# A change to a kernel

A Trainium2 kernel in Tile. Each change is traced through the code before it is run; then its result is given, and at the end why.

## The inputs

From the reference program:

~~~python
D_MODEL = 1024
BATCH = 1
SEQ = 256
DEPTH = 1
N_META = 16
CHUNK = 128
Q_BLOCK = 128
PAD = CHUNK - N_META
D_SSD = 2 * D_MODEL
SSD_HEAD_DIM = 64
H_SSD = D_SSD // SSD_HEAD_DIM
SSD_GROUPS = 4
D_STATE = 128
CONV_K = 4
CONV_DIM = D_SSD + 2 * SSD_GROUPS * D_STATE
H_ATT = 16
ATT_HEAD_DIM = 64
D_ATT = H_ATT * ATT_HEAD_DIM
N_COLS = D_SSD + CONV_DIM + H_SSD + D_ATT + 3 * D_ATT + H_ATT + 2 * D_MODEL
EPS = 1e-6
DEPTH_2 = 2
CONV_CH = 512
N_HEADS = 8
HEAD_DIM = 64
ATTN_CH = N_HEADS * HEAD_DIM
D_MIX = CONV_CH + ATTN_CH
D_IN = 2 * CONV_CH + 3 * ATTN_CH
CONV_K_2 = 31
GRID_W = 64
WIN_R = 8
WIN_C = 16
Q_CB = 16
N_CB = GRID_W // Q_CB
BAND_C = Q_CB + WIN_C
D_FF = 2816
N_EXPERTS = 8
TOP_K = 2
D_FF_EXPERT = 3584
MOE_BLK = 128
N_DENSE = (DEPTH_2 + 1) // 2
N_MOE = DEPTH_2 // 2
D_PLE = 256
LN_EPS = 1e-5
DEEPNORM_ALPHA = (2.0 * DEPTH_2) ** 0.25
DEEPNORM_BETA = (8.0 * DEPTH_2) ** -0.25
_drawn_inputs = setup_inputs
def setup_inputs(seed=0):
    out = dict(first_inputs(seed))
    for name, value in second_inputs(seed + 1).items():
        if name != "x":
            out[name + "_2"] = value
    return out
def setup_inputs(seed=0):
    import zlib
    import numpy as np
    out = dict(_drawn_inputs(seed))
    spreads = {}
    factors = {'b_in_2': 5.729,
     'conv_b_2': 5.953,
     'conv_ln_g_2': 7.331,
     'conv_ln_b_2': 14.11,
     'rpb_2': 64.0,
     'ple_gate_b_2': 25.535,
     'b_out_2': 3.403}
    for name, (base, spread) in spreads.items():
        noise = np.random.default_rng([zlib.crc32(name.encode()), seed]).standard_normal(out[name].shape)
        drawn = base * np.exp(spread * noise) if base else spread * noise
        out[name] = __import__('jax').numpy.asarray(drawn.astype(out[name].dtype))
    for name, factor in factors.items():
        out[name] = (out[name] * factor).astype(out[name].dtype)
    return out
~~~

## The kernel

This version passes the check below. Parts that the changes do not touch are left out, as marked.

~~~python
from contextlib import ExitStack
import numpy as np
import concourse.bass as bass
import concourse.tile as tile
from concourse import mybir
F32 = mybir.dt.float32
F32R = mybir.dt.float32r
BF16 = mybir.dt.bfloat16
I32 = mybir.dt.int32
AF = mybir.ActivationFunctionType
OP = mybir.AluOpType
AX = mybir.AxisListType
PSUM = bass.MemoryType.PSUM
P = 128
D = 1024
NT = 2
KD = 8
META = 16
TALL = META + NT * P
# ... lines 20 to 30 left out
NE = 8
FE = 3584
NJ = FE // 512
# ... lines 34 to 49 left out
def _stream1(w_in, w_ps, w_pa, w_out):
# ... lines 51 to 65 left out
    for j in range(4):
        u += _cols(w_in[:, O_G + D + 256 * j:O_G + D + 256 * (j + 1)])
# ... lines 68 to 70 left out
def _stream_mix(w, wo, pw, pg):
    u = _rows(pw, D)
# ... lines 73 to 87 left out
def _stream_moe(w1, w3, w2):
    out = np.empty((NE, 6 * NJ, P, UNIT), np.float32)
    for e in range(NE):
        for j in range(NJ):
            c = slice(512 * j, 512 * j + 512)
# ... lines 93 to 95 left out
def _consts():
    i = np.arange(P)
    ident = np.eye(P)
# ... lines 99 to 105 left out
    return np.concatenate([ident, tri, stri, caus, sgn, iota, less], 1).astype(np.float32)
_, C_TRI, C_STRI, C_CAUS, C_SGN, C_IOTA, C_LESS = 0, 128, 256, 384, 512, 513, 641
# ... lines 108 to 118 left out
def _host(i):
# ... lines 120 to 122 left out
    a["x"] = g["x"].reshape(NT, P, D)
# ... lines 124 to 138 left out
    for l in range(2):
# ... lines 140 to 142 left out
        a["cols2"].append(np.concatenate(
            [_per_part(g["b_in_2"][l])] + [_per_part(g["conv_w_2"][l][t]) for t in range(31)]
            + [_per_part(g[n][l]) for n in ("conv_b_2", "conv_ln_g_2", "conv_ln_b_2")], 1))
        a["rows2"].append(np.stack([g[n][l] for n in ("b_out_2", "ln1_g_2", "ln1_b_2", "ple_gate_b_2",
                                                     "ln2_g_2", "ln2_b_2")]))
        t = np.pad(g["rpb_2"][l], ((0, 0), (0, 0), (0, 1)), constant_values=NEG)[:, dr, dc].reshape(4, 2, NT, P, NT * P)
        a["rpb"].append(t.transpose(0, 3, 1, 2, 4).reshape(4, P, 1024))
        a["pT"].append(_kt(np.ascontiguousarray(g["p_2"][l, 0].T)))
# ... lines 151 to 153 left out
    a["wm"] = _stream_moe(g["moe_w1_2"][0], g["moe_w3_2"][0], g["moe_w2_2"][0])
    a["wr"] = np.concatenate([_flat(_kt(g["w_router_2"][0])), _per_part(g["ln2_g_2"][1]), _per_part(g["ln2_b_2"][1])], 1)
    return a
R_PRE, R_SSD, R_POST, R_AL = 0, 1024, 3072, 4096
def _steps(order):
    return [(e, order[:i].count(e)) for i, e in enumerate(order)]
def _moe_order(steps):
    out = []
    for i in range(len(steps) + 1):
        if i < len(steps):
            out += [(steps[i][0], 6 * steps[i][1] + t) for t in ((0, 2, 1, 3) if steps[i][0] in TURNS else range(4))]
        if i:
# ... lines 166 to 172 stand in the diff
FIXED = [e for e, _ in _moe_order(STEPS)].index(4)
class Unit:
    def __init__(self, raw, parts, width):
        self.raw = raw.rearrange("p (k c) -> p k c", c=width)
        self.parts = [[t.rearrange("p (k c) -> p k c", c=width) for t in p] for p in parts]
        self.n = UNIT // width
    def __call__(self, k, c=slice(None)):
        i, k = divmod(k, self.n // len(self.parts))
        return [t[:, k, c] for t in self.parts[i]]
class Kern:
    def __init__(self, tc, ctx, A, nring=(4, 3)):
# ... lines 184 to 190 left out
        self.ps = ctx.enter_context(tc.tile_pool(name="ps", bufs=1, space=PSUM))
        self.hold = ctx.enter_context(ExitStack())
        self.x1 = self.hold.enter_context(tc.tile_pool(name="hold", bufs=1, side="right")).tile([P, NT, D], F32, name="ha")
# ... lines 194 to 197 left out
        if "wm" in A:
            self.srcs += [(A["wm"][0, u], e in WIDE) for e, u in _moe_order(STEPS)[:FIXED]]
    def load_ident(self):
        self.cst = self.const.tile([P, N_CONST], F32, name="cst")
        self.nc.scalar.dma_start(self.cst[:, :P], self.A["consts"][:, :P])
        self.ident = self.cst[:, :P]
    def load_consts(self):
# ... lines 205 to 212 left out
        nc.vector.tensor_copy(self.identb, self.ident)
        self.nidentb = self.const.tile([P, P], BF16, name="nidentb")
        nc.vector.tensor_scalar(self.nidentb, self.ident, -1.0, None, op0=OP.mult)
# ... lines 216 to 219 left out
    def bank(self, shape, name):
        return self.ps.tile(shape, F32, name=name, bufs=2 if name == "tp" else 3)
    def prepare(self, src, split=True):
        nc = self.nc
        raw = self.next_of(self.raws).tile([P, UNIT], F32, name="raw")
        nc.sync.dma_start(raw, src)
        out, w = [], UNIT // HALVES
        for i in range(HALVES if split else 0):
# ... lines 228 to 231 left out
            nc.scalar.copy(hi, x)
            nc.vector.tensor_sub(lo, x, hi.bitcast(F32))
            out.append((hi, lo))
        return raw, out
    def next_of(self, pools):
        pools.append(pools.pop(0))
        return pools[-1]
    def rows_unit(self, width):
        while self.srcs and len(self.ready) <= self.ahead:
            self.ready.append(self.prepare(*self.srcs.pop(0)))
        return Unit(*self.ready.pop(0), width)
# ... lines 243 to 249 left out
    def f_out(self, out, w, c, x, t0, t1):
        n = w.n
        for k in range(n):
            if w.parts:
                self.mm3(out, *w(k, slice(c, c + P)),
# ... lines 255 to 257 left out
    def t_out(self, outs, w, k0, x, t0, kall):
        n = w.n
        for tb in range(NT):
            for k in range(n):
                kk = k0 + k
                s = slice(t0 + tb * P, t0 + (tb + 1) * P)
                self.mm3(outs[tb], x[0][:, kk, s], x[1][:, kk, s], *w(k),
                         kk == 0, kk == kall - 1)
    def t_jobs(self, jobs, x, t0=0):
        for tb in range(NT):
            s = slice(t0 + tb * P, t0 + (tb + 1) * P)
            for outs, w, ks in jobs:
                for k, kk, start, stop in ks:
                    if w.parts:
                        self.mm3(outs[tb], x[0][:, kk, s], x[1][:, kk, s], *w(k), start, stop)
                    else:
                        self.nc.tensor.matmul(outs[tb], x[2][:, kk, s], w.raw[:, k], start=start, stop=stop)
    def split(self, hi, lo, src):
        self.nc.scalar.copy(hi, src)
# ... lines 277 to 296 left out
    def row(self, pool, src, off, n, name, bufs=None, eng=None):
# ... lines 298 to 311 left out
    def first_block(self):
        tc, nc, A = self.tc, self.nc, self.A
        with ExitStack() as ctx:
            ph = ctx.enter_context(tc.tile_pool(name="b1", bufs=1))
            u = (ph.tile([P, KD, TALL], F32R, name="uhi"), ph.tile([P, KD, TALL], F32R, name="ulo"))
# ... lines 317 to 324 left out
            with tc.tile_pool(name="ssd", bufs=1, side="right") as sp:
                af = self.x1.rearrange("p a b -> p (a b)").rearrange("p (k t) -> p k t", t=NT * P)
                with tc.tile_pool(name="att", bufs=1) as ap:
                    for g in range(5):
                        new = self.b1_qkv(ap, g, u) if g < 4 else self.b1_xbc(sp, 0, u)
                        if g:
                            self.b1_att(ap, g - 1, *old, af)
                        old = new
# ... lines 333 to 338 left out
                for g in range(4):
# ... lines 340 to 343 left out
                    self.b1_ssd(sp, g, parts.pop(g), zw, y)
            self.rowp = self.hold.enter_context(tc.tile_pool(name="rows", bufs=1, side="right"))
# ... lines 346 to 348 left out
            with tc.tile_pool(name="mrg", bufs=1, side="right") as mp:
                return self.b1_merge(mp, yp, u, y, af, p1)
    def b1_gate(self, j, half, u, dst):
        w = self.cols_unit()
        for e in range(2):
            m = 8 * half + 2 * j + e
            acc = self.bank([P, NT * P], "acc")
            self.f_out(acc, w, e * P, u, META, TALL)
            self.nc.scalar.activation(dst[e], acc, AF.Tanh, scale=0.5, bias=self.hgb[:, m:m + 1])
    def b1_norm(self, u, others):
        tc, nc, A = self.tc, self.nc, self.A
        with tc.tile_pool(name="nrm", bufs=1, side="right") as pool:
            xs = []
            self.load_ident()
            xm = pool.tile([META, D], F32, name="xm")
            for tb in range(NT):
                x = pool.tile([P, D], F32, name=f"x{tb}")
                nc.sync.dma_start(x, A["x"][tb])
                xs.append((x, P, META + tb * P))
                if tb == 0:
                    g = self.row(pool, A["rows1"], R_PRE, D, "gpre", eng=nc.sync)
                    nc.sync.dma_start(xm, A["meta"])
                    xs.append((xm, META, 0))
            others()
            self.load_consts()
            for x, n, c0 in xs:
                xn = pool.tile([P, D], F32, name="xn", bufs=3)[:n]
# ... lines 376 to 384 left out
    def b1_dt(self, sc, rp, u, raw, al):
# ... lines 386 to 392 left out
        with tc.tile_pool(name="dt", bufs=1, side="right") as pool:
# ... lines 394 to 419 left out
            for c, (a, b) in enumerate(cks):
                nc.tensor.transpose(tp[:b - a, c, :], x[:, a:b], self.ident[:N, :N])
            nc.vector.tensor_copy(spt[:META, 0], tp[:META, 0])
            nc.vector.tensor_copy(spt[:, 1:], tp[:, 1:])
        adt = rp.tile([P, 3, 32], F32, name="adt")
        nc.vector.tensor_mul(adt[:META, 0], spt[:META, 0, :32], abc[:META])
        nc.vector.tensor_mul(adt[:, 1:], spt[:, 1:, :32], abc[:, None, :].to_broadcast([P, 2, 32]))
        sm = self.bank([P, 8, 32], "sm")
        mm = nc.tensor.matmul
        tri, ones, M = self.tri, self.ones, META
# ... lines 430 to 472 left out
        self.rnck = self.dram.tile([16, TALL], F32, name="rnck")
        for src, dst, n, ck in ((nckn, self.rnck, 16, cks),
                                (acs[:, 1:], self.racs, 32, ((0, P), (P, 2 * P)))):
            tp = self.bank([P, TALL], "tp")
            for c, (a, b) in enumerate(ck):
                nc.tensor.transpose(tp[:n, a:b], src[:b - a, c], self.ident[:b - a, :b - a])
            t = rp.tile([32, TALL], F32, name="rows", bufs=2)[:n, :ck[-1][1]]
            nc.vector.tensor_copy(t, tp[:n, :ck[-1][1]])
            nc.scalar.dma_start(dst, t)
    def conv_tile(self, sp, ps, m, out):
        nc, c = self.nc, self.cols1
        w = [c[:, 25 + 24 * t + m:26 + 24 * t + m] for t in range(4)]
        acc = sp.tile([P, TALL], F32, name="cacc", bufs=2)
        nc.scalar.activation(acc, ps, AF.Identity, bias=c[:, 1 + m:2 + m], scale=w[3])
        for d in (1, 2, 3):
            nc.vector.scalar_tensor_tensor(acc[:, d:], ps[:, :TALL - d], w[3 - d], acc[:, d:],
                                           op0=OP.mult, op1=OP.add)
        th = sp.tile([P, TALL], F32, name="cth", bufs=1)
        nc.scalar.activation(th, acc, AF.Tanh, scale=0.5)
        nc.vector.scalar_tensor_tensor(out, th, 1.0, acc, op0=OP.add, op1=OP.mult)
    def b1_xbc(self, sp, g, u):
        nc = self.nc
        cks = ((0, META), (META, META + P), (META + P, TALL))
        bc = sp.tile([P, 2, TALL], F32, name="bc", bufs=2)
        w = self.cols_unit()
        for j in range(2):
            acc = self.bank([P, TALL], "acc")
            self.f_out(acc, w, j * P, u, 0, TALL)
            self.conv_tile(sp, acc, 16 + 4 * j + g, bc[:, j])
        bt = sp.tile([P, 2, P], F32, name="bt", bufs=2)
        tp = self.bank([P, 4, P], "tp")
        nc.tensor.transpose(tp[:META, 0, :], bc[:, 0, :META], self.ident)
        nc.tensor.transpose(tp[:, 1, :], bc[:, 0, META:META + P], self.ident)
        nc.scalar.copy(bt[:META, 0], tp[:META, 0])
        nc.scalar.copy(bt[:, 1], tp[:, 1])
        xf = []
        for j in range(4):
            if j % 2 == 0:
                w = self.cols_unit()
            acc = self.bank([P, TALL], "acc")
            self.f_out(acc, w, (j % 2) * P, u, 0, TALL)
            x = sp.tile([P, TALL], F32, name="xf", bufs=4)
            self.conv_tile(sp, acc, 4 * g + j, x)
            xf.append(x)
        xt = sp.tile([P, 3, 512], F32, name="xt", bufs=2)
        for c, (a, b) in enumerate(cks):
            n = b - a
            tp = self.bank([P, 4, P], "tp")
            for j in range(4):
                nc.tensor.transpose(tp[:n, j, :], xf[j][:, a:b], self.ident)
            nc.scalar.copy(xt[:n, c], tp[:n].rearrange("p a b -> p (a b)"))
        return bc, bt, xt
    def b1_z(self, sp, g, u):
# ... lines 526 to 528 left out
        for k0 in (0, 4):
            w = self.rows_unit(512)
            self.t_out(zp, w, k0, u, META, KD)
        for tb in range(NT):
# ... lines 533 to 535 left out
    def b1_ssd(self, sp, g, parts, zw, y):
        nc, A, s = self.nc, self.A, self.s
        bc, bt, xt = parts
        cks = ((0, META), (META, META + P), (META + P, TALL))
        gn = self.row(sp, A["rows1"], R_SSD + 512 * g, 512, "gn", bufs=1)
        hs = slice(8 * g, 8 * g + 8)
        def hb(t, n=P):
            return t[:n, hs][:, :, None].to_broadcast([n, 8, 64])
# ... lines 544 to 547 left out
        nc.vector.tensor_mul(v8(xw[:META]), v8(xt[:META, 0]), hb(s["dd"][:, 0], META))
        st = self.bank([P, 512], "sm")
        nc.tensor.matmul(st, bt[:META, 0], xw[:META], start=True, stop=True)
        nc.scalar.copy(h[0], st)
# ... lines 552 to 557 left out
        for c in (1, 2):
# ... lines 559 to 586 left out
            for j in range(4):
                nc.tensor.transpose(tp[:, j], yt[:, j * P:(j + 1) * P], self.ident)
            tt = slice((c - 1) * P, c * P)
            self.split(y[0][:, 4 * g:4 * g + 4, tt], y[1][:, 4 * g:4 * g + 4, tt], tp)
    def b1_qkv(self, ap, g, u):
        nc = self.nc
        cks = ((0, META), (META, META + P), (META + P, TALL))
# ... lines 594 to 596 left out
        k = ap.tile([P, 2, TALL], F32, name="k", bufs=2)
        v = ap.tile([P, 2, TALL], F32, name="v", bufs=1)
        vt = ap.tile([P, 3, 256], F32, name="vt", bufs=2)
        z = ap.tile([P, 2, NT * P], F32, name="z", bufs=2)
        for dst, t0 in ((q, META), (k, 0), (v, 0)):
            w = self.cols_unit()
            for j in range(2):
                acc = self.bank([P, TALL], "acc")[:, t0:]
                self.f_out(acc, w, j * P, u, t0, TALL)
                if dst is q:
                    for e in range(2):
                        r = slice(64 * e, 64 * e + 64)
                        nc.scalar.activation(q[r, j, e], acc[r], AF.Copy, scale=-0.125)
                else:
                    nc.scalar.copy(dst[:, j], acc)
        for c, (s0, s1) in enumerate(cks):
            n = s1 - s0
            tp = self.bank([P, 2, P], "tp")
            for j in range(2):
                nc.tensor.transpose(tp[:n, j, :], v[:, j, s0:s1], self.ident)
            nc.scalar.copy(vt[:n, c], tp[:n].rearrange("p a b -> p (a b)"))
        w = self.cols_unit()
        for j in range(2):
            acc = self.bank([P, TALL], "acc")[:, META:]
            self.f_out(acc, w, j * P, u, META, TALL)
            nc.scalar.activation(z[:, j], acc, AF.Tanh, scale=0.5)
            nc.vector.scalar_tensor_tensor(z[:, j], z[:, j], 1.0, acc, op0=OP.add, op1=OP.mult)
# ... lines 624 to 656 stand in the diff
        if hd == 0:
            self.ck = ap.tile([P, 4, TALL], F32, name="ck", bufs=CKB)
            nc.scalar.dma_start(self.ck, self.all_rows(self.rnck, 4 * g, 4, 0, TALL))
        ck = self.ck[:, hd]
        out = []
        for tb in range(NT):
            n = META + (tb + 1) * P
# ... lines 664 to 670 stand in the diff
            sm = self.small.tile([P, 1], F32, name="smx", bufs=4)
            nc.scalar.activation(L, L, AF.Exp, bias=mx, scale=-1.0, accum_out=sm)
            nc.vector.reciprocal(sm, sm)
            nc.vector.tensor_scalar(L, L, sm, None, op0=OP.mult)
            out.append(L)
        return out
    def b1_merge(self, mp, yp, u, y, af, p1):
        tc, nc, A = self.tc, self.nc, self.A
        T = NT * P
        a = self.transposed()
        self.split(a[0], a[1], af)
        mhi = mp.tile([P, KD, T], F32R, name="mhi")
# ... lines 683 to 702 left out
        outs = [[self.ps.tile([P, 512], F32, name="sm" if c * tb else "acc", bufs=3) for tb in range(NT)]
                for c in range(2)]
        gp = self.row(yp, A["rows1"], R_POST, D, "ylo", eng=nc.sync)
        xr = yp.tile([P, NT, D], F32, name="p1")
        for tb in range(NT):
# ... lines 708 to 710 left out
        for some in ([(0, 0)], [(0, 4), (1, 0), (1, 4)]):
            self.t_jobs([(outs[c], self.rows_unit(512), [(k, k0 + k, k0 + k == 0, k0 + k == KD - 1) for k in range(4)])
                         for c, k0 in some], (mhi, mlo))
        for tb in range(NT):
            for c in range(2):
                cc = slice(512 * c, 512 * c + 512)
                nc.scalar.activation(scr, outs[c][tb], AF.Square, accum_out=ss[:, tb, c:c + 1])
                nc.vector.tensor_mul(self.x1[:, tb, cc], outs[c][tb], gp[:, cc])
        g, b = self.rowk(A["rows_in"], 0), self.rowk(A["rows_in"], D)
        hT = self.transposed()
        with tc.high_priority():
            for tb in range(NT):
                v = self.small.tile([P, 1], F32, name="ssv")
                nc.vector.tensor_add(v, ss[:, tb, 0:1], ss[:, tb, 1:2])
                nc.vector.tensor_scalar(v, v, 1.0 / D, EPS, op0=OP.mult, op1=OP.add)
                r = self.rstd(v)
                x1 = self.x1[:, tb]
                for c in range(2):
                    cc = slice(512 * c, 512 * c + 512)
# ... lines 730 to 733 left out
    def layer_norm(self, x, out, g, b, n=D, eps=LN_EPS):
# ... lines 735 to 747 left out
        for j in range(k):
            c = slice(512 * j, 512 * j + 512)
            nc.vector.scalar_tensor_tensor(out[:, c], x[:, c], mv[:, 0:1], g[:, c], op0=OP.subtract, op1=OP.mult)
            nc.vector.scalar_tensor_tensor(out[:, c], out[:, c], r, b[:, c], op0=OP.mult, op1=OP.add)
    def to_f(self, h, tb, hT):
        for q in range(2):
            tp = self.bank([P, 4, P], "tp")
            for k in range(4):
                self.nc.tensor.transpose(tp[:, k], h[:, (4 * q + k) * P:(4 * q + k + 1) * P], self.ident)
            hi, lo, whole = (t[:, 4 * q:4 * q + 4, tb * P:tb * P + P] for t in hT)
            self.nc.scalar.copy(whole, tp)
            self.split(hi, lo, tp)
    def rowk(self, src, off, name="row"):
        return self.row(self.rowp, src, off, D, "row", bufs=2)
    def second_block(self, hT, out):
        tc, nc = self.tc, self.nc
        keep = self.ctx.enter_context(tc.tile_pool(name="keep2", bufs=1))
        h, other = self.x1, keep.tile([P, NT, D], F32, name="hb")
# ... lines 766 to 777 left out
        for tb in range(NT):
            nc.sync.dma_start(out[tb], other[:, tb])
    def ple_load(self, l):
        T = NT * P
# ... lines 782 to 785 left out
    def ple_prod(self, l):
        phi, plo = self.p
        self.pw = self.hp.tile([P, NT, D], F32, name="pw")
        w = self.rows_unit(D)
        for tb in range(NT):
            for c in range(2):
                acc = self.bank([P, 512], "acc")
                for kk in range(2):
                    s = slice(tb * P, tb * P + P)
                    cc = slice(512 * c, 512 * c + 512)
                    self.mm3(acc, phi[:, kk, s], plo[:, kk, s], *w(kk, cc), kk == 0, kk == 1)
                self.nc.scalar.copy(self.pw[:, tb, 512 * c:512 * c + 512], acc)
        if l == 0:
            self.ple_load(1)
        else:
            self.pb = [self.row(self.hp, self.A["rows2"], (6 * l + 3) * D + 512 * c, 512, n)
                       for c, n in enumerate(("pT", "phi"))]
    def transposed(self):
        return tuple(self.hp.tile([P, KD, NT * P], F32 if n == "hh" else F32R, name=n) for n in ("hhi", "hlo", "hh"))
    def mix(self, l, h, hT, h1):
        tc, nc, A = self.tc, self.nc, self.A
        T = NT * P
        self.ple_prod(l)
        with ExitStack() as ctx:
            mp = ctx.enter_context(tc.tile_pool(name="mix", bufs=1, side="right"))
            cl = mp.tile([P, 156], F32, name="cols2")
            nc.scalar.dma_start(cl, A["cols2"][l])
            rows = [self.rowk(A["rows2"], (6 * l + j) * D) for j in range(3)]
# ... lines 814 to 839 left out
            def logits(hd):
                Ls.append(self.nb_logits(mp, hd, q, k, A["rpb"][l]))
            for j in range(2):
                for dst, c0 in ((q, 8), (k, 12)):
                    w = self.cols_unit()
                    for e in range(2):
# ... lines 846 to 848 left out
                        if dst is q:
                            for d in range(2):
                                h64 = slice(64 * d, 64 * d + 64)
# ... lines 852 to 860 left out
            for k0 in (0, 4):
                w = self.rows_unit(512)
                self.t_out(vp, w, k0, hT, 0, KD)
            for tb in range(NT):
                nc.scalar.copy(v[:, tb], vp[tb])
            cat = (mp.tile([P, KD, T], F32R, name="cathi"), mp.tile([P, KD, T], F32R, name="catlo"))
            for hd in range(8):
                if hd + 2 < 8:
                    logits(hd + 2)
                self.nb_out(mp, hd, Ls.pop(0), v, cl, cat)
# ... lines 871 to 881 left out
            for tb in range(NT):
                nc.vector.scalar_tensor_tensor(r[:, tb], h[:, tb], ALPHA, rows[0], op0=OP.mult, op1=OP.add)
            cn = mp.tile([P, NT, 512], F32, name="q")
            for tb in range(NT):
                tp = self.bank([P, 4, P], "sm")
                for m in range(4):
                    nc.tensor.transpose(tp[:, m], cv[:, m, tb * P:tb * P + P], self.ident)
                self.layer_norm(tp.rearrange("p a b -> p (a b)"), cn[:, tb], None, None, n=512)
            for m in range(4):
                tp = self.bank([P, T], "sm")
                for tb in range(NT):
                    nc.tensor.transpose(tp[:, tb * P:tb * P + P], cn[:, tb, m * P:m * P + P], self.ident)
# ... lines 894 to 901 left out
            outs = [[self.ps.tile([P, 512], F32, name="sm" if c * tb else "acc", bufs=3) for tb in range(NT)]
                    for c in range(2)]
            for k0 in (4, 0):
                self.t_jobs([(outs[c], self.rows_unit(512), [(k, k0 + k, k0 + k == 4, k0 + k == 3) for k in range(4)])
                             for c in range(2)], cat)
            nT = self.transposed()
            with tc.high_priority():
                for tb in range(NT):
                    for c in range(2):
                        cc = slice(512 * c, 512 * c + 512)
                        nc.vector.tensor_add(r[:, tb, cc], r[:, tb, cc], outs[c][tb])
                    self.layer_norm(r[:, tb], h1[:, tb], rows[1], rows[2])
                    self.to_f(h1[:, tb], tb, nT)
            return nT
    def nb_logits(self, mp, hd, q, k, rpb):
        nc = self.nc
        T = NT * P
        m, e = divmod(hd, 2)
# ... lines 920 to 923 left out
        for tb in range(NT):
            sp = self.bank([P, T], "acc")
            nc.tensor.matmul(sp, q[:, m, e, tb * P:tb * P + P], k[:, m], start=True, stop=True)
            L = mp.tile([P, T], F32, name="L", bufs=6)
            mx = self.small.tile([P, 1], F32, name="mx", bufs=4)
            nc.vector.tensor_tensor_reduce(out=L, in0=sp, in1=self.rb[:, e, tb], scale=1.0, scalar=-3e38,
                                           op0=OP.add, op1=OP.max, accum_out=mx)
            nc.vector.tensor_scalar(mx, mx, -1.0, None, op0=OP.mult)
            sm = self.small.tile([P, 1], F32, name="smx", bufs=4)
            nc.scalar.activation(L, L, AF.Exp, bias=mx, accum_out=sm)
            nc.vector.reciprocal(sm, sm)
            nc.scalar.activation(L, L, AF.Copy, scale=sm)
            out.append(L)
        return out
    def nb_out(self, mp, hd, L, v, cl, cat):
        nc = self.nc
        T = NT * P
# ... lines 941 to 956 stand in the diff
                                           op0=OP.add, op1=OP.subtract)
    def ple(self, h, hT, r, pb, pgs):
        nc, A = self.nc, self.A
        for c in range(2):
            outs = [self.bank([P, 512], "acc") for _ in range(NT)]
            self.t_jobs([(outs, self.rows_unit(512), [(k, k0 + k, k0 + k == 0, k0 + k == KD - 1) for k in range(4)])
                         for k0 in (0, 4)], hT)
            cc = slice(512 * c, 512 * c + 512)
            for tb in range(NT):
                t = pgs[:, tb]
                nc.vector.tensor_add(t, outs[tb], pb[c])
# ... lines 968 to 971 left out
    def dense(self, l, h, hT, h2):
        tc, nc, A = self.tc, self.nc, self.A
        T = NT * P
        with ExitStack() as ctx:
            fp = ctx.enter_context(tc.tile_pool(name="ffn", bufs=1, side="right"))
            r = h
            pb = self.rowk(A["rows2"], (6 * l + 3) * D)
            self.ple(h, hT, r, [pb[:, :512], pb[:, 512:]], fp.tile([P, NT, 512], F32, name="ghi"))
            g2 = self.rowk(A["rows2"], (6 * l + 4) * D)
            b2 = self.rowk(A["rows2"], (6 * l + 5) * D)
# ... lines 982 to 996 left out
            outs = [[self.ps.tile([P, 512], F32, name="sm" if c * tb else "acc", bufs=3) for tb in range(NT)]
                    for c in range(2)]
            for i, n in ((0, 8), (8, 8), (16, 8), (24, 8), (32, 12)):
                jobs = []
                for j in range(i, i + n, 4):
                    w = self.rows_unit(512)
                    for q in range(4):
                        c, k = divmod(j + q, KF)
                        jobs.append((outs[c], w, [(q, k, k == 0, k == KF - 1)]))
                self.t_jobs(jobs, (ghi, glo))
            nT = self.transposed()
            with tc.high_priority():
                for tb in range(NT):
                    for c in range(2):
                        cc = slice(512 * c, 512 * c + 512)
                        nc.vector.tensor_add(r[:, tb, cc], r[:, tb, cc], outs[c][tb])
# ... lines 1013 to 1015 left out
    def moe(self, l, h, hT, out):
        tc, nc, A = self.tc, self.nc, self.A
        mm = nc.tensor.matmul
        with ExitStack() as ctx:
            raw2 = ctx.enter_context(tc.tile_pool(name="raw2", bufs=3))
            mp = ctx.enter_context(tc.tile_pool(name="moe", bufs=1))
            self.gat = ctx.enter_context(tc.tile_pool(name="gat", bufs=1))
            self.xgs, self.xns, self.ohs = [], [self.gat] * 2, [self.gat] * 2
# ... lines 1024 to 1027 left out
            rt = rctx2.enter_context(tc.tile_pool(name="rt", bufs=1))
            wrh, wrl = self.wr
            thi = mp.tile([P, NT, D], F32R, name="thi")
            tlo = mp.tile([P, NT, D], F32R, name="tlo")
            with tc.high_priority():
# ... lines 1033 to 1038 left out
                nc.scalar.copy(lt, lp)
                lq = self.bank([P, NT, NE], "sm")
                for tb in range(NT):
                    nc.tensor.transpose(lq[:, tb], lt[:, tb * P:tb * P + P], self.ident[:NE, :NE])
# ... lines 1043 to 1062 left out
                pos = rt.tile([P, NT, NE], F32, name="pos")
                nc.vector.scalar_tensor_tensor(pos, pp[:, :2], 1.0, sel, op0=OP.add, op1=OP.mult)
                nc.vector.tensor_scalar(pos, pos, -1.0, None, op0=OP.add)
                mx = rt.tile([P, NT], F32, name="rmx")
                gs = rt.tile([P, NT], F32, name="rsum")
                gate = rt.tile([P, NT, NE], F32, name="gate")
                nc.vector.tensor_reduce(mx, lg, axis=AX.X, op=OP.max, negate=True)
                for tb in range(NT):
                    nc.scalar.activation(gate[:, tb], lg[:, tb], AF.Exp, bias=mx[:, tb:tb + 1])
                nc.vector.tensor_mul(gate, gate, sel)
                nc.vector.tensor_reduce(gs, gate, axis=AX.X, op=OP.add)
                nc.vector.reciprocal(gs, gs)
                nc.vector.tensor_mul(gate, gate, gs[:, :, None].to_broadcast([P, NT, NE]))
# ... lines 1076 to 1078 left out
                oh = self.one_hot(pos, first)
# ... lines 1080 to 1115 left out
                some = rt.tile([P, NE + 1], F32, name="some", bufs=2)
# ... lines 1117 to 1128 left out
            for tb in range(NT):
                choose(posp[:, tb, :NE], pos[:, tb], perm, NE)
                choose(gatep[:, tb, :NE], gate[:, tb], perm, NE)
# ... lines 1132 to 1138 left out
            first = self.gather(gate, first, oh)
            rctx2.close()
            self.hctx.close()
            self.hold.close()
            raw4 = ctx.enter_context(tc.tile_pool(name="raw4", bufs=1, side="right"))
            self.raws = [raw4] + self.raws
            self.ahead = 3
            self.mp = ctx.enter_context(tc.tile_pool(name="exp", bufs=1, side="right"))
            self.xgs, self.xns, self.ohs = [], [self.gat] * 2, [self.gat] * 2
            def narrow():
                self.raws = [p for p in self.raws if p is not raw3]
            def widen():
                rctx.close()
# ... lines 1152 to 1158 stand in the diff
                          for e, u in _moe_order(STEPS)[FIXED:]]
            a, b, q = P, P // 2, P // 4
# ... lines 1161 to 1167 stand in the diff
                            at = KD * i + 4 * c + k
# ... lines 1169 to 1181 stand in the diff
                    some.enter_context(tc.If(n > i))
                    e = nc.sync.value_load(who[0:1, NE + i:NE + i + 1], min_val=0, max_val=NE - 1)
                    steps = _steps((2,) * NJ)
                    self.srcs, self.ready = [(self.wsrc(e, u),) for _, u in _moe_order(steps)], []
                    self.passes(posp, gatep, steps, r, {}, [{2: [(NE + 1 + i, a)]}], done=done)
    def last_norm(self, x, sums, out, st, g, b, dst):
        nc = self.nc
        cc = [slice(512 * i, 512 * i + 512) for i in range(2)]
        xs = []
        for c in range(2):
            xs.append(next(sums))
            for tb in range(NT):
                nc.vector.bn_stats(st[:, tb, c], xs[c][tb])
        mv = self.small.tile([P, NT, 2], F32, name="mv2", bufs=1)
        for tb in range(NT):
# ... lines 1197 to 1200 left out
        for tb in range(NT):
            mu, rr = mv[:, tb, 0:1], r[:, tb:tb + 1]
            if tb == 0:
# ... lines 1204 to 1206 left out
                nc.scalar.activation(o, xs[1][tb][:, 256:], AF.Identity, scale=rr, bias=m)
                nc.vector.tensor_mul(o, o, g[:, 768:])
                nc.vector.tensor_add(o, o, b[:, 768:])
            for c in range(2):
                n = 512 - 256 * (c > tb)
                s = slice(512 * c, 512 * c + n)
                o = out[tb][:, s]
                nc.vector.scalar_tensor_tensor(o, xs[c][tb][:, :n], mu, g[:, s], op0=OP.subtract, op1=OP.mult)
                nc.vector.scalar_tensor_tensor(o, o, rr, b[:, s], op0=OP.mult, op1=OP.add)
                nc.sync.dma_start(dst[tb][:, cc[c]], out[tb][:, cc[c]])
        for tb in range(NT):
            nc.scalar.copy(x[:, tb, cc[1]], xs[1][tb])
    def wsrc(self, e, u):
        return self.A["wm"][bass.ds(e, 1), u].rearrange("a p c -> (a p) c")
    def one_hot(self, pos, group):
        oh = self.gat.tile([P, NT, 2 * P], F32R, name="oh")
        at = 0
        for e, n in sum(group.values(), []):
            for tb in range(NT):
                self.nc.vector.tensor_scalar(oh[:, tb, at:at + n], self.iota[:, :n], pos[:, tb, e:e + 1], None,
                                             op0=OP.is_equal)
            at += n
        return oh
    def gather(self, gate, group, oh):
        nc = self.nc
        mm = nc.tensor.matmul
        blocks = sum(group.values(), [])
        starts = [sum(n for _, n in blocks[:i]) for i in range(len(blocks) + 1)]
        width = starts[-1]
        gsl = self.gat.tile([P, 3], F32, name="gsl", bufs=5)
        xs = [tuple(self.turn_of(self.xgs, [P, KD, P], "xg") for _ in range(2)) if n == P else
              (self.turn_of(self.xns, [P, KD, n], "xn", F32),) for _, n in blocks]
        for k in range(0, KD, 2):
            for i, src in enumerate(self.t):
                acc = self.bank([P, 2, 2 * P], "acc")
                for q in range(2):
                    for tb in range(NT):
                        mm(acc[:, q, :width], src[:, tb, (k + q) * P:(k + q + 1) * P], oh[:, tb, :width],
                           start=tb == 0, stop=tb == 1)
                for (_, n), at, x in zip(blocks, starts, xs):
                    src, dst = acc[:, :, at:at + n], x[i if n == P else 0][:, k:k + 2]
                    if n == P or i == 0:
                        nc.scalar.copy(dst, src)
                    else:
                        nc.vector.tensor_add(dst, dst, src)
        gp = self.bank([P, 3], "sm")
        out = []
        for i, ((e, n), at, x) in enumerate(zip(blocks, starts, xs)):
            tp = self.bank([P, NT, P], "tp")
            for tb in range(NT):
                o = oh[:, tb, at:at + n].bitcast(F32)
                for a in range(0, P, n):
                    mm(tp[a:a + n, tb], o, self.ident, start=True, stop=True)
                    mm(gp[a:a + n, i:i + 1], o, gate[:, tb, e:e + 1], start=tb == 0, stop=tb == 1)
            ohT = self.turn_of(self.ohs, [P, NT, P], "ohT")
            nc.scalar.copy(ohT, tp)
            out.append((e, x, ohT, gsl[:, i:i + 1]))
        nc.vector.tensor_copy(gsl[:, :len(blocks)], gp[:, :len(blocks)])
        return {e: [out.pop(0) for _ in b] for e, b in group.items()}
    def turn_of(self, pools, shape, name, dtype=F32R):
        pool = self.next_of(pools)
        return pool.tile(shape, dtype, name=name, bufs=pools.count(pool))
    def passes(self, pos, gate, steps, r, got, groups, aside=(), events={}, done=None):
        todo, left, ys = None, None, {}
        groups = list(groups)
        for i, step in enumerate(steps + [None]):
# ... lines 1273 to 1278 stand in the diff
            later = None
            if step:
                e, j = step
                out, later = self.hidden([b[1] for b in got[e]], e in TURNS)
                new = (e, j, out)
            if left:
                self.scatter(left, r)
                left = None
            if not step:
                break
# ... lines 1289 to 1295 stand in the diff
                self.down(ys[e], gs, j, here, (0,))
                later()
                self.down(ys[e], gs, j, here, (1,))
                if j == NJ - 1:
                    left = self.scaled(ys[e], got[e])
            else:
                later()
            todo = new
        done(self.last_sums(r, todo, ys, got, aside))
    def last_sums(self, r, todo, ys, got, aside):
        nc = self.nc
        e, j, gs = todo
        here = [b[0] in aside for b in got[e]]
        cc = [slice(512 * i, 512 * i + 512) for i in range(2)]
        def scatter(c, parts):
            for tb in range(NT):
                for i, (_, ohT, t) in enumerate(parts):
                    nc.tensor.matmul(outs[tb], ohT[:, tb], t, start=c == 0 and i == 0, stop=i == len(parts) - 1)
                if c == 0:
                    nc.vector.tensor_add(r[:, tb, cc[0]], r[:, tb, cc[0]], outs[tb])
        self.down(ys[e], gs, j, here, (0,))
        outs = [self.bank([P, 512], "acc") for _ in range(NT)]
        parts = self.scaled(ys[e], got[e], (0,))
        self.down(ys[e], gs, j, here, (1,), {1: lambda: scatter(0, parts)})
        yield [r[:, tb, cc[0]] for tb in range(NT)]
        outs = [self.bank([P, 512], n) for n in ("acc", "sm")]
        for tb in range(NT):
            nc.tensor.matmul(outs[tb], self.ident, r[:, tb, cc[1]], start=True, stop=False)
        with self.tc.high_priority():
            parts = self.scaled(ys[e], got[e], (1,))
            scatter(1, parts)
        yield outs
    def hidden(self, xs, turns):
        nc, mp = self.nc, self.mp
        if turns:
            hs = self.products(xs)
        else:
            accs = []
            for i in range(2):
                accs.append(self.bank([P, 512], "acc"))
                for k0 in (0, 4):
                    w = self.rows_unit(512)
                    for k in range(4):
                        self.pair(accs[i], xs[0], k0 + k, w, k, k0 == 0, k0 + 4 == KD, 4)
            hs = [accs]
        for h in hs:
# ... lines 1342 to 1345 left out
        def later():
            for x, h in zip(xs, hs):
# ... lines 1348 to 1350 left out
                for k in range(4):
                    i = nc.tensor.transpose(tp[:, k], h[0][:, k * P:k * P + P], self.ident)
                    if k == 0:
                        self.tc.keep_in_program_order(i)
                if len(h) == 2:
                    gh, gl = (mp.tile([P, 4, P], F32R, name="egs", bufs=4) for _ in range(2))
                    self.split(gh, gl, tp)
                    out.append((gh, gl))
                else:
                    out.append((self.gated(tp, x[0].shape[-1]),))
        return out, later
    def products(self, xs):
# ... lines 1363 to 1369 stand in the diff
                            self.pair(acc, x, k0 + k, w, k, k0 == 0, k0 + 4 == KD, 4)
                    continue
                n = x[0].shape[-1]
                m = P // n // 2
                for k in range(0, 4, m):
                    for i, w in enumerate(ws):
                        for q in range(m):
                            at = P // 2 * i + n * q
                            self.nc.tensor.matmul(h[0][at:at + n], x[0][:, k0 + k + q], w.raw[:, k + q],
                                                  start=k0 + k == 0, stop=k0 + k + m == KD)
        return hs
    def gated(self, tp, n):
# ... lines 1382 to 1394 left out
    def pair(self, out, x, kx, w, k, first, last, n):
        if len(x) == 2:
            self.mm3(out, x[0][:, kx], x[1][:, kx], *w(k), first and k == 0, last and k == n - 1)
        else:
            s = x[0].shape[-1]
            m = P // s
            h = s * (k % m)
            self.nc.tensor.matmul(out[h:h + s], x[0][:, kx], w.raw[:, k], start=first and k < m,
                                  stop=last and k >= n - m)
    def down(self, ys, gs, j, aside, halves=(0, 1), between={}):
        nc = self.nc
        outs = [[self.ps.tile([P, 512], F32, name=n, bufs=3) for n in ("sm", "acc")] if a else y
# ... lines 1407 to 1413 stand in the diff
                        between[k]()
            for y, o, a in zip(ys, outs, aside):
                if not a:
                    continue
                if j == 0:
                    nc.scalar.copy(y[c], o[c])
                else:
                    nc.vector.tensor_add(y[c], y[c], o[c])
    def scaled(self, ys, blocks, halves=(0, 1)):
        nc, mp = self.nc, self.mp
        out = []
        for c in halves:
            for y, (_, _, ohT, gate) in zip(ys, blocks):
                yh = mp.tile([P, 512], F32R, name="yh", bufs=2)
                yl = mp.tile([P, 512], F32R, name="yl", bufs=2)
                nc.scalar.activation(yh, y[c], AF.Copy, scale=gate)
                nc.vector.scalar_tensor_tensor(yl, y[c], gate, yh.bitcast(F32), op0=OP.mult, op1=OP.subtract)
                out += [(c, ohT, yh), (c, ohT, yl)]
        return out
    def scatter(self, parts, r):
        nc = self.nc
        for c in range(2):
            some = [p for p in parts if p[0] == c]
            for tb in range(NT):
                acc = self.bank([P, 512], "acc")
                for i, (_, ohT, t) in enumerate(some):
                    nc.tensor.matmul(acc, ohT[:, tb], t, start=i == 0, stop=i == len(some) - 1)
                cc = slice(512 * c, 512 * c + 512)
# ... lines 1442 to 1446 left out
def kernel(**inputs):
# ... lines 1448 to 1453 left out
    out = nc.dram_tensor("out_0", (NT, P, D), F32, kind="ExternalOutput").ap()
# ... lines 1455 to 1457 left out
    return np.asarray(r.results[0]["out_0"]).reshape(1, NT * P, D)
~~~

## The check

Each version is built for the chip and then run in the instruction-level simulator with its race detector on. The run must end, and the outputs must be finite and agree with the reference within bounds. A version can fail by a data race, a semaphore race, a deadlock, NaN or inf, wrong values, a read of memory that it has not written, or a refusal by the build. The simulator fills memory that was never written with NaN and refuses most reads of bytes that still belong to an earlier tile. Tile gives a tile its slot at its first write; tiles of one tag take their slots in the order in which the code first writes them, while other ready work may be reordered; a deadlock over slots is found when the kernel is built. The race detector takes semaphore waits and drains, with what follows from them, as order. Queue order serves between TensorE's matmuls and transposes, except in the row-tile case below; on another engine it does not order a compute instruction's write after an earlier compute instruction's read, whatever the distance. It also counts as data races, when nothing orders them, two engines on one PSUM bank and 32-partition quadrant, reads included; two matmuls from different row tiles of one tiling mode into one bank and quadrant; and two Pool instructions in which different Q7 cores both read or both write the same 16 partitions, the cores being counted from each operand's start partition. A wait on an engine's compute instruction covers its earlier compute instructions. Most reads of SBUF or PSUM bytes last written under another tensor's name are refused, padding included.

## Change 1, to the kernel above

~~~diff
--- before.py
+++ after.py
@@ -166,7 +166,8 @@
             out += [(steps[i - 1][0], 6 * steps[i - 1][1] + t) for t in (4, 5)]
     return out
 TURNS = (0, 1, 4, 5, 6, 7)
-STEPS = _steps((0, 0, 0, 4, 0, 4, 0, 4, 0, 4, 0, 4, 4, 4) + (1, 5, 6) * NJ + (2, 7) * NJ + (3,) * NJ)
+STEPS = _steps((0, 0, 0, 4, 0, 4, 0, 4, 2, 0, 2, 4, 2, 0) + (2, 4) * 3 + (2, 5) + (1, 6, 7) * NJ + (3, 5) * (NJ - 1) + (3,))
+EARLY = (13, 17)
 WIDE = (1, 2, 3)
 MORE = 5
 WHOLE = [a + i for a in (0, 52) for i in (1, 2, 3, 4, 15, 16)]
@@ -624,33 +625,37 @@
         return q, k, vt, z
     def b1_att(self, ap, g, q, k, vt, z, a):
         nc = self.nc
-        last = None
-        for hd in range(5):
-            if hd < 4:
-                new = self.b1_logits(ap, g, hd, q, k)
-            if last:
-                m, e = divmod(hd - 1, 2)
-                r = slice(64 * e, 64 * e + 64)
-                if e == 0:
-                    o = self.bank([P, NT * P], "sm")
+        heads = [self.b1_logits(ap, g, hd, q, k) for hd in range(2)]
+        for m in range(2):
+            if m == 0:
+                heads.append(self.b1_logits(ap, g, 2, q, k))
+            o = self.bank([P, NT * P], "sm")
+            tpm = self.bank([META, 2, NT, P], "sm")
+            pm = ap.tile([META, 2, NT, P], F32, name="pm", bufs=2)
+            pts = []
+            for e in range(2):
                 tpx = self.bank([P, 3, P], "tp")
-                tpm = self.bank([META, NT, P], "sm")
-                for tb, L in enumerate(last):
-                    nc.tensor.transpose(tpm[:, tb], L[:, :META], self.ident)
+                for tb, L in enumerate(heads.pop(0)):
+                    nc.tensor.transpose(tpm[:, e, tb], L[:, :META], self.ident)
                     nc.tensor.transpose(tpx[:, tb], L[:, META:META + P], self.ident)
                     if tb:
                         nc.tensor.transpose(tpx[:, 2], L[:, META + P:], self.ident)
-                pt = ap.tile([P, 3, P], F32, name="pt", bufs=2)
-                pm = ap.tile([META, NT, P], F32, name="pm", bufs=2)
-                nc.scalar.copy(pt, tpx)
-                nc.vector.tensor_copy(pm, tpm)
-                vc = slice(128 * m + 64 * e, 128 * m + 64 * e + 64)
-                nc.tensor.matmul(o[r], vt[:META, 0, vc], pm.rearrange("p a b -> p (a b)"), start=True, stop=False)
-                nc.tensor.matmul(o[r], vt[:, 1, vc], pt[:, :2].rearrange("p a b -> p (a b)"), start=False, stop=False)
-                nc.tensor.matmul(o[r, P:], vt[:, 2, vc], pt[:, 2], start=False, stop=True)
-                if e:
-                    nc.vector.scalar_tensor_tensor(a[:, 2 * g + m], o, 0.5, z[:, m], op0=OP.mult, op1=OP.mult)
-            last = new
+                pts.append(ap.tile([P, 3, P], F32, name="pt", bufs=4))
+                nc.scalar.copy(pts[e], tpx)
+            nc.vector.tensor_copy(pm, tpm)
+            if m == 0:
+                heads.append(self.b1_logits(ap, g, 3, q, k))
+            for i in range(3):
+                for e in range(2):
+                    at = 64 * e
+                    vc = slice(128 * m + at, 128 * m + at + 64)
+                    if i == 0:
+                        nc.tensor.matmul(o[at:at + 64], vt[:META, 0, vc], pm[:, e].rearrange("p a b -> p (a b)"), start=True, stop=False)
+                    elif i == 1:
+                        nc.tensor.matmul(o[at:at + 64], vt[:, 1, vc], pts[e][:, :2].rearrange("p a b -> p (a b)"), start=False, stop=False)
+                    else:
+                        nc.tensor.matmul(o[at:at + 64, P:], vt[:, 2, vc], pts[e][:, 2], start=False, stop=True)
+            nc.vector.scalar_tensor_tensor(a[:, 2 * g + m], o, 0.5, z[:, m], op0=OP.mult, op1=OP.mult)
     def b1_logits(self, ap, g, hd, q, k):
         nc = self.nc
         m, e = divmod(hd, 2)
@@ -664,7 +669,7 @@
             sp = self.bank([P, TALL], "sm")[:, :n]
             nc.tensor.matmul(sp, q[:, m, e, tb * P:(tb + 1) * P], k[:, m, :n], start=True, stop=False)
             nc.tensor.matmul(sp[:, n - P:], self.nidentb, self.causb, start=False, stop=True)
-            L = ap.tile([P, TALL], F32, name="L", bufs=4)[:, :n]
+            L = ap.tile([P, TALL], F32, name="L", bufs=6)[:, :n]
             mx = self.small.tile([P, 1], F32, name="mx", bufs=4)
             nc.vector.tensor_tensor_reduce(out=L, in0=sp, in1=ck[:, :n], scale=1.0, scalar=3e38,
                                            op0=OP.add, op1=OP.min, accum_out=mx)
@@ -941,16 +946,20 @@
         m, e = divmod(hd, 2)
         if e == 0:
             self.o = self.bank([P, T], "sm")
-        o, r = self.o, slice(64 * e, 64 * e + 64)
+        o = self.o
         tp = self.bank([P, 2, T], "tp")
         for tb in range(NT):
             for c in range(2):
                 nc.tensor.transpose(tp[:, c, tb * P:tb * P + P], L[tb][:, c * P:c * P + P], self.ident)
-        pt = mp.tile([P, 2, T], F32, name="pt", bufs=2)
-        nc.scalar.copy(pt, tp)
-        for c in range(2):
-            nc.tensor.matmul(o[r], v[:, c, 64 * hd:64 * hd + 64], pt[:, c], start=c == 0, stop=c == 1)
+        if e == 0:
+            self.pts = []
+        self.pts.append(mp.tile([P, 2, T], F32, name="pt", bufs=3))
+        nc.scalar.copy(self.pts[e], tp)
         if e:
+            for c in range(2):
+                for i, pt in enumerate(self.pts):
+                    at = 64 * (hd - 1 + i)
+                    nc.tensor.matmul(o[64 * i:64 * i + 64], v[:, c, at:at + 64], pt[:, c], start=c == 0, stop=c == 1)
             bv = cl[:, 16 + m:17 + m]
             nc.scalar.activation(cat[0][:, 4 + m], o, AF.Identity, bias=bv)
             nc.vector.scalar_tensor_tensor(cat[1][:, 4 + m], o, bv, cat[0][:, 4 + m].bitcast(F32),
@@ -1152,7 +1161,7 @@
                 more = ctx.enter_context(tc.tile_pool(name="more", bufs=1, side="right"))
                 self.xgs = [more] * 4
                 self.xns = [more] * 3 + self.xns
-                self.ohs = [more] * 4 + self.ohs
+                self.ohs = [more] * 5 + self.ohs
                 self.ya = more
             es = [nc.sync.value_load(who[0:1, i:i + 1], min_val=0, max_val=NE - 1) for i in range(1, NE)]
             self.srcs += [(A["wm"][0, u] if e == 0 else self.wsrc(es[e - 1], u), e in WIDE)
@@ -1161,7 +1170,7 @@
             fin, stats, gb = [], [], []
             def rows():
                 for i in range(2):
-                    t = self.ya.tile([P, D], F32, name=f"y{5 + i}")
+                    t = self.ya.tile([P, D], F32, name=f"y{6 + i}")
                     for c in range(2):
                         acc = self.bank([P, 4, P], "acc")
                         for k in range(4):
@@ -1169,13 +1178,13 @@
                             mm(acc[:, k], self.gb[:, at:at + 1].to_broadcast([P, P]), self.ident, start=True, stop=True)
                         nc.scalar.copy(t[:, 512 * c:512 * c + 512], acc.rearrange("p a b -> p (a b)"))
                     gb.append(t)
-                fin.extend(self.ya.tile([P, D], F32, name=n) for n in ("y7", "y8"))
+                fin.extend([self.ya.tile([P, D], F32, name="y8"), self.turn_of(self.xgs, [P, D], "xg", F32)])
                 stats.append(self.mp.tile([P, NT, 2, 6], F32, name="stats"))
             def done(sums):
                 self.last_norm(r, sums, fin, stats[0], *gb, out)
             self.passes(posp, gatep, STEPS, r, first, [
-                {4: [(4, b)]}, {1: [(1, a), (NE, b)], 5: [(5, b)]},
-                {6: [(6, q)], 7: [(7, q)]}, {2: [(2, a)]}, {3: [(3, a)]}], (NE, 4, 5, 6, 7), {2: narrow, 3: widen, len(STEPS) - NJ + 2: rows}, done)
+                {4: [(4, b)]}, {2: [(2, a)]}, {1: [(1, a), (NE, b)], 5: [(5, b)]},
+                {6: [(6, q)], 7: [(7, q)]}, {3: [(3, a)]}], (NE, 2, 4, 5, 6, 7), {2: narrow, 3: widen, len(STEPS) - NJ: rows}, done)
             n = nc.values_load(who[0:1, NE + MORE:], min_val=0, max_val=MORE)
             with ExitStack() as some:
                 for i in range(MORE):
@@ -1273,6 +1282,8 @@
             new = None
             if i in events:
                 events[i]()
+            if len(steps) > NJ and i in EARLY:
+                got.update(self.gather(gate, groups[0], self.one_hot(pos, groups.pop(0))))
             for e, _ in steps[i:i + (3 if i > 5 else 1)]:
                 if e not in got:
                     got.update(self.gather(gate, groups[0], self.one_hot(pos, groups.pop(0))))
@@ -1289,7 +1300,7 @@
             if todo:
                 e, j, gs = todo
                 if j == 0:
-                    ys[e] = [self.ya.tile([P, D], F32, name=f"y{7 if b[0] == 4 else b[0]}") if b[0] in aside else
+                    ys[e] = [self.ya.tile([P, D], F32, name="y%d" % {4: 7, 2: 6}.get(b[0], b[0])) if b[0] in aside else
                              [self.bank([P, 512], "sm") for _ in range(2)] for b in got[e]]
                     ys[e] = [[y[:, :512], y[:, 512:]] if b[0] in aside else y for y, b in zip(ys[e], got[e])]
                 here = [b[0] in aside for b in got[e]]
@@ -1363,7 +1374,7 @@
         hs = [[self.bank([P, 512], "acc") for _ in x] for x in xs]
         for k0 in (0, 4):
             ws = [self.rows_unit(512) for _ in range(2)]
-            for x, h in list(zip(xs, hs))[::1 if k0 == 0 else -1]:
+            for x, h in list(zip(xs, hs))[::-1 if k0 == 0 else 1]:
                 if len(x) == 2:
                     for w, acc in zip(ws, h):
                         for k in range(4):
@@ -1407,7 +1418,7 @@
                 for y, a in zip(ys, aside)]
         for c in halves:
             w = self.rows_unit(512)
-            for y, g, a in list(zip(outs, gs, aside))[::1 if c == 0 else -1]:
+            for y, g, a in list(zip(outs, gs, aside))[::-1 if c == 0 else 1]:
                 for k in range(4):
                     self.pair(y[c], g, k, w, k, a or j == 0, a or j == NJ - 1, 4)
                     if k in between:
~~~

### Trace

1. Hunks, in order.
 - STEPS is reordered and EARLY is added.
 - b1_att: two heads are processed together; the `tpm`, `pm`, `pt` shapes and bufs and the order of `o` matmuls change ("sm"/"tp" banks).
 - b1_logits: L goes from 4 to 6 bufs.
 - nb_out: the `o` matmuls move to the odd head, with `pt` at 3 bufs.
 - widen: `more` gets 5 ohT slots.
 - rows/fin: names y6, y7, y8, and one "xg" tile.
 - passes: group order, aside set, event index, EARLY gathers, `ys` names.
 - products and down: block order reversed.

2. STEPS count. Expert 0 stands at 0,1,2,4,6,9,13; expert 4 at 3,5,7,11,15,17,19; expert 2 at 8,10,12,14,16,18,20; expert 5 at 21 and then 44,46,...,54; (1,6,7) fills 22 to 42; expert 3 stands at 43,45,...,55. Each has seven steps, 56 in all. The first four steps are still 0,0,0,4, so FIXED stays the index of the first 4. `_moe_order` gives four units of step i, then units 4,5 of step i-1. `passes` takes four in `hidden`, then two in `down`. Expert 2 is not in TURNS and takes range(4), matching the non-turn branch. Stream and consumer agree.

3. Gathers. At i=3, {4}. At i=6 steps[6:9] are 0,4,2, so {2}. At i=13 EARLY takes {1,5}; at i=17 it takes {6,7}. At i=41 steps[41:44] are 6,7,3, so {3}. Five groups, each popped once, each before its hidden. In the MORE call len(steps)=7, so `len(steps) > NJ` is false and EARLY stays off.

4. Do the gathered tiles find slots? xg: 2 takes two and 1 takes two, making four. 3 at i=41 needs two; expert 2's last hidden is i=20, so they are free. xn: 4, NE and 5 go to `more` (three); 6 and 7 go to `gat`, whose earlier holder can only be expert 0, last read by the hidden at i=13. ohT: 4, 2, 1, NE, 5 fill five in `more`; 6 and 7 use `gat`, where expert 0's ohT is last used by the scatter at i=15, before i=17. 3 reuses one; 4's is free after the scatter at i=21. gsl has 5 bufs and at i=17 at most four gathers are live. Closed.

5. y names. y7: expert 4 until `scaled` at i=20, then 7 (first down at i=25, last at i=43), then a gb row. y6: expert 2 until i=21, then 6 from i=24 to i=42, then a gb row at i=49. y8: NE until i=41, then fin. y5: expert 5 from i=22 to i=55 with nobody after it. The old rows used y5, which 5 now holds; the new base 6 avoids it. Each single-buffer tag has disjoint users in code order.

6. Can the fin tile in "xg" starve a later gather? It is [P,1024] F32, 4096 bytes, the same as [P,8,128]. It is first written in last_norm, after 3's gather. `done` writes it again in the MORE blocks, so it stays live to the end and one of four slots is held. Each MORE gather needs two, and three remain besides. Slots come from a free pool, so the held one need not come round. Each half of it is written before its `nc.sync.dma_start(dst[tb]...)`: columns 0-511 by c=0, and 512-1023 by `o` at c=1. Closed.

7. PSUM during the passes. "sm" has three banks. 0, 1 and 3 each keep two for ys, with live ranges ending at i=14, 41 and the end, which do not meet. The third serves aside outs and `gp`. Expert 2, now aside, adds only transient use: `nc.scalar.copy(y[c], o[c])` at j==0, later `tensor_add`. With 1 and NE, reversed order writes NE's "sm", then y[0], then after the copy y[1]; three suffice even without release. "acc": hidden(1) takes three; the following down needs one in half (1), once lines 1342 to 1345 and later() have evacuated h, as before.

8. Reversal in products. At k0=0, NE is first and reads `w.raw`, then 1 reads parts; the accumulation starts still follow `k0 == 0`. At k0=4 the order is 1, NE. Both blocks have start at k0=0 and stop at k0=4 whatever their order. `rows_unit` calls stand before the loop, so ring demand is unchanged. In `down`, `between` is given only for expert 3, with one block, so reversal does not repeat it.

9. Adjacent 6 and 7 are new: `gated` of 7 is written in later() before down(6, half 1) reads 6's. Its tag and bufs are in lines 1382 to 1394, left out. NE then 5 was already an adjacent narrow pair at n=64; for n=32 nothing printed settles it. This stays open as a residual.

10. b1_att. Logits 0,1,2 give six L tiles, hence bufs=6; two pops free four before logits(3) takes two. tpm [16,2,2,128] F32 is 2048 bytes, exactly one bank; all four (e,tb) parts are written by transposes before `tensor_copy(pm, tpm)`. tpx has all three chunks. "sm" holds tpm, o and one transient sp: three. `o` is first written after logits(3)'s sp, and freed by the final scalar_tensor_tensor. pt at 4 covers two per m.

11. Interleaved groups in `o`. Does e=1's start wipe e=0's bits? o[0:64] is quadrants 0,1 and o[64:128] is 2,3. The Trainium skill's PSUM page says a starting matmul clears only the bank × quadrants it writes, so the groups are independent. Within each half the order stays start, middle, stop. The K=16 matmul has row start 0, as do the K=128 ones. `products` already interleaves such groups. Closed.

12. nb_out. At odd hd, i=0 uses head hd-1 and i=1 uses hd, so at=64*(hd-1+i) picks v correctly. self.pts resets on even heads; with three pt slots the next pair's second tile waits only on matmuls already issued. `o` is read after both c. The name `r` is removed and the visible tail uses only o, cl and cat.

13. Space: the att pool grows by 2176 (L), 3072 (pt) and 2048 (pm) bytes, mix by 2048, `more` by 1024. Totals cannot be formed from the printed lines.

14. Rows at 49: gb tiles need y6 and y7, free at 42 and 43; stats and fin are filled before `done`. Expert 5's last down is at i=55, its scatter at i=56 before the break, so r is complete before last_sums.

15. Weighing: no fault was met. The riskiest new access is the long-lived fin tile in "xg", closed by `self.xgs = [more] * 4` with three slots left for two. Unprinted `gated` buffering and space totals remain the doubt. A pass is forecast.

Verdict before the run: it passes the check (chance of passing: 75 in 100).

### Result

The version passed the check. It also gave the right result on a Trainium2 chip.

## Why change 1 passed

A near version deadlocked:

~~~text
DeadlockException: Deadlock detected!
Tile ohT_11899 (needed by I-11900, InstTensorCopy from kernel.py::1271) is waiting for a slot of tag 'ohT' (without tag= or offset=, a tile's tag is its name) of pool 'more' (bufs=4); all of that tag's slots are held by ohT_10415, ohT_10629, ohT_11343, ohT_11354.
Tile xg_11906 (needed by I-11913, InstTensorCopy from kernel.py::1258) is waiting for a slot of tag 'xg' (without tag= or offset=, a tile's tag is its name) of pool 'more' (bufs=4); all of that tag's slots are held by xg_10573, xg_10574, xg_11269, xg_11270.
[cut]
~~~

From that version to this one:

~~~diff
--- before.py
+++ after.py
@@ -1162,5 +1162,5 @@
                 self.xgs = [more] * 4
                 self.xns = [more] * 3 + self.xns
-                self.ohs = [more] * 4 + self.ohs
+                self.ohs = [more] * 5 + self.ohs
                 self.ya = more
             es = [nc.sync.value_load(who[0:1, i:i + 1], min_val=0, max_val=NE - 1) for i in range(1, NE)]
@@ -1283,6 +1283,8 @@
             if i in events:
                 events[i]()
+            if len(steps) > NJ and i in EARLY:
+                got.update(self.gather(gate, groups[0], self.one_hot(pos, groups.pop(0))))
             for e, _ in steps[i:i + (3 if i > 5 else 1)]:
-                if e not in got or len(steps) > NJ and i in EARLY and e == step[0]:
+                if e not in got:
                     got.update(self.gather(gate, groups[0], self.one_hot(pos, groups.pop(0))))
             later = None
~~~

The early gathers could most easily have broken the slots. They run at i=13 for `{1, 5}` and i=17 for `{6, 7}`, while experts 4 and 2 still hold tiles. The separate line `if len(steps) > NJ and i in EARLY:` pops one group per index, so `{3}` waits until i=41.

The near version tested `e == step[0]` inside the loop over `steps[i:i + 3]`. At i=13 the window is 0, 2, 4: one match. At i=17 it is 4, 2, 4: two matches, so `{6, 7}` and `{3}` were both gathered. Expert 3 needs two `xg`, but 2 and 1 hold all four: the message's `xg` line. Here 2's last hidden is at i=20, so its `xg` are free by i=41.

The other hunk fits the `ohT` line. With `[more] * 4`, blocks 4, 2, 1, NE fill `more`, 5 and 6 take `gat`, and 7 returns to `more`, where 4's tile stays until the scatter at i=21. So ohT_11899 is likely 7's. With `[more] * 5`, 5 stays in `more`, 6 and 7 take `gat`, and 3 takes a freed slot.

The rule, that a tile waits while all slots of its tag are held, comes from the message. Whether either hunk alone would deadlock: not run.

The trace in hindsight. Step 4 decided it, with step 3: five groups each popped once, four `xg` for experts 2 and 1, and five `ohT` in `more` before 6 and 7 turn to `gat`. Recounted against STEPS, the indices 13, 17, 20, 21, 41 and 49 hold, as do the growth figures of 2176, 3072 and 2048 bytes. One clause is false: step 8 says that `between` is given only for expert 3, but `last_sums` also runs at the end of each MORE call, under key 2. That call has one block too, so the step's conclusion stands.

Step 9 left `gated` at n=32 open, and step 13 left the space totals open, both on left-out lines; the pass settles both for this build, and the chip run gave the right result. Step 7 relied on unseen evacuation lines. The `gat` holder in step 4 rests on the first gather's group, whose definition is left out, though the empty `self.xgs` there supports narrow blocks.

To carry over. When gathers are moved ahead in an expert schedule, count how often the trigger fires over the whole look-ahead window, repeated experts included, and then follow each rotating pool list to see which live block holds every slot at that index.
